# A change to a kernel

A Trainium2 kernel in raw Bass for eight cores. Each change is traced through the code before it is run; then its result is given, and at the end why.

## The inputs

From the reference program:

~~~python
D_MODEL = 1024
BATCH = 8
SEQ = 2048
DEPTH = 1
GRID_W = 64
CTX_LEN = 256
CONV_W = 512
CONV_K = 3
N_HEADS = 8
N_KV_HEADS = 2
HEAD_DIM = 64
ATT_W = N_HEADS * HEAD_DIM
KV_W = N_KV_HEADS * HEAD_DIM
WINDOW = 128
BLOCK = 128
ROPE_BASE = 10000.0
N_GROUPS = 4
EXPERTS_PER_GROUP = 8
N_EXPERTS = N_GROUPS * EXPERTS_PER_GROUP
TOP_K = 2
EXPERT_FF = 256
N_MOD = 6
NORM_EPS = 1e-6
NEG_INF = -1e30
IN_SIZES = (CONV_W, CONV_W, CONV_W, ATT_W, KV_W, KV_W, D_MODEL, D_MODEL)
IN_COLS = sum(IN_SIZES)
KV_OFF = 3 * CONV_W + ATT_W
kernel_name = 'hybrid_shortconv_swa_hmoe_dit_block'
def setup_inputs(seed: int = 0) -> dict:
    key = jax.random.key(seed)
    ks = jax.random.split(key, 24)
    f32 = jnp.float32
    D = D_MODEL
    def nrm(k, shape, scale):
        return jax.random.normal(k, shape, f32) * scale
    return {
        'x': nrm(ks[0], (BATCH, SEQ, D), 1.0),
        'c': nrm(ks[1], (BATCH, D), 1.0),
        'ctx': nrm(ks[2], (BATCH, CTX_LEN, D), 1.0),
        'c_ctx': nrm(ks[3], (D,), 1.0),
        'w_ada': nrm(ks[4], (DEPTH, D, N_MOD * D), 0.5 * D ** -0.5),
        'b_ada': nrm(ks[5], (DEPTH, N_MOD * D), 0.02),
        'norm1_g': 1.0 + nrm(ks[6], (DEPTH, D), 0.01),
        'w_in': nrm(ks[7], (DEPTH, D, IN_COLS), D ** -0.5),
        'w_conv': nrm(ks[8], (DEPTH, CONV_K, CONV_W), CONV_K ** -0.5),
        'b_conv': nrm(ks[9], (DEPTH, CONV_W), 0.02),
        'w_a': nrm(ks[10], (DEPTH, CONV_W, D), CONV_W ** -0.5),
        'w_b': nrm(ks[11], (DEPTH, ATT_W, D), ATT_W ** -0.5),
        'sink': nrm(ks[12], (DEPTH, N_HEADS), 0.5),
        'w_o': nrm(ks[13], (DEPTH, D, D), D ** -0.5),
        'norm2_g': 1.0 + nrm(ks[14], (DEPTH, D), 0.01),
        'w_group': nrm(ks[15], (DEPTH, D, N_GROUPS), D ** -0.5),
        'b_group': nrm(ks[16], (DEPTH, N_GROUPS), 0.01),
        'w_router': nrm(ks[17], (DEPTH, D, N_EXPERTS), D ** -0.5),
        'b_router': nrm(ks[18], (DEPTH, N_EXPERTS), 0.01),
        'w_up': nrm(ks[19], (DEPTH, N_EXPERTS, D, 2 * EXPERT_FF), D ** -0.5),
        'w_down': nrm(ks[20], (DEPTH, N_EXPERTS, EXPERT_FF, D), EXPERT_FF ** -0.5),
        'final_g': 1.0 + nrm(ks[21], (D,), 0.01),
    }
~~~

## The kernel

This version passes the check below. Parts that the changes do not touch are left out, as marked.

~~~python
# ... lines 1 to 3 stand in the diff
import concourse.mybir as mybir
from concourse.bass_utils import run_bass_kernel_spmd
F32 = mybir.dt.float32
BF16 = mybir.dt.bfloat16
I32 = mybir.dt.int32
ALU = mybir.AluOpType
AF = mybir.ActivationFunctionType
AX = mybir.AxisListType
L = 2048
CTX = 256
D = 1024
NE = 32
BIG = 1.0e30
CAP = 256
# ... lines 18 to 24 stand in the diff
    ENGS = ("pe", "act", "dve", "pool", "sp")
    PAGE = 64
    def __init__(self, nc, stack):
        self.nc = nc
        self.stack = stack
        self.ops = []
# ... lines 31 to 36 left out
    def _dsem(self, key):
        if key not in self.dsems:
            self.dsems[key] = self.stack.enter_context(self.nc.semaphore("dsem_%d" % len(self.dsems)))
# ... lines 40 to 62 left out
        if x.tensor.name.startswith("ps"):
# ... lines 64 to 71 left out
    def op(self, eng, fn, reads=(), writes=(), dma=None):
        oid = len(self.ops)
        deps = set()
        rc = set()
        for r in reads:
            rc.update(self.cells(r))
        wc = set()
        for w in writes:
            wc.update(self.cells(w))
        for c in rc:
            w = self.wr.get(c)
            if w is not None:
                deps.add(w)
            if c[0].startswith("ps"):
                deps.update(v for k, v in self.rd.get(c, {}).items() if k != eng)
        for c in wc:
            w = self.wr.get(c)
            if w is not None:
                deps.add(w)
            r = self.rd.get(c)
            if r:
                deps.update(r.values())
        tag = ("d", oid) if dma is not None else eng
        self.ops.append(dict(eng=eng, fn=fn, deps=deps, dma=dma, sig=False, seg=self.seg))
        for c in rc:
            if c not in wc:
                self.rd.setdefault(c, {})[tag] = oid
        for c in wc:
            self.wr[c] = oid
            self.rd[c] = {}
        return oid
    def emit(self, between):
        ops = self.ops
# ... lines 105 to 129 left out
        for o in ops:
# ... lines 131 to 140 left out
            for k, v in need.items():
# ... lines 142 to 144 left out
                waits.append((k, v))
            prog[o["seg"]][e].append((waits, o))
# ... lines 147 to 155 left out
        for sg in range(nseg):
            with nc.Block() as block:
                for e in self.ENGS:
                    lst = prog[sg][e]
# ... lines 160 to 162 left out
                    def body(eng, lst=lst, fin=fin):
                        for waits, o in lst:
                            for k, v in waits:
                                eng.wait_ge(semof(k), v)
                            ins = o["fn"](eng)
# ... lines 168 to 170 left out
                        for k, v in fin:
                            eng.wait_ge(semof(k), v)
                    dict(pe=block.tensor, act=block.scalar, dve=block.vector, pool=block.gpsimd, sp=block.sync)[e](body)
            if sg < nseg - 1:
                between[sg]()
def build_program():
    nc = bass.Bass("TRN2", target_bir_lowering=False)
# ... lines 178 to 185 stand in the diff
    wmoe_d = DIN("wmoe", [NE * 128, 6144]); rc_d = DIN("rconst", [128, RC_N]); um_d = DIN("um", [128, 128])
    c2_d = DIN("c2", [128, L]); s2_d = DIN("s2", [128, L]); id_d = DIN("ident", [128, 128])
    m01_d = DIN("m01", [128, 256])
    pm_d = DIN("pm", [128, 128])
    h2_d = nc.dram_tensor("h2_rows", [L, D], BF16).ap()
    wc16_d = nc.dram_tensor("w_cast", [NE * 384, 2080], BF16).ap()
    acc_d = nc.dram_tensor("acc_rows", [L, D], F32).ap()
    list_d = nc.dram_tensor("slot_list", [NE * L, 2], I32).ap()
    out_d = nc.dram_tensor("out", [L, D], F32, kind="ExternalOutput").ap()
    with ExitStack() as st:
        def SB(n, s, dt):
            return st.enter_context(nc.sbuf_tensor("s_" + n, list(s), dt))
        NBYTES = 203264
        BT = SB("B", [128, NBYTES // 2], BF16)
        def rg(off, n, dt=BF16):
            es = 2 if dt == BF16 else 4
            v = BT[:, off // 2:(off + n * es) // 2]
            return v if dt == BF16 else v.bitcast(dt)
        O_HT, O_WS, O_QO, O_UC, O_MT, O_KV, O_CS, O_PB, O_TM, O_MD, O_W3 = (
            0, 36864, 61440, 77824, 94272, 127040, 147776, 155968, 168256, 178560, 194944)
        assert all(o % 64 == 0 for o in (O_UC, O_MT, O_KV, O_CS, O_PB, O_TM, O_MD, O_W3))
        HT = rg(O_HT, 8 * 2304).rearrange("p (k n) -> p k n", k=8)
# ... lines 208 to 210 left out
        cvT = rg(O_UC, 8192).rearrange("p (j n) -> p j n", j=4)
        wof = rg(O_UC, 8192).rearrange("p (k n) -> p k n", k=8)
        mT = rg(O_MT, 16384).rearrange("p (k n) -> p k n", k=8)
        cvf = rg(O_MT, 8192, F32).rearrange("p (j n) -> p j n", j=4)
        xs8 = [rg(O_MT + i * 4096, 1024, F32) for i in range(8)]
        kT = rg(O_KV, 4608).rearrange("p (a n) -> p a n", a=2)
        Vx = rg(O_KV + 9216, 5760).rearrange("p (t n) -> p t n", n=320)
        C2 = rg(O_CS, 2048); S2 = rg(O_CS + 4096, 2048)
        mslot = rg(O_PB, 4096); junk = rg(O_PB + 8192, 1024); fill = rg(O_PB + 10240, 512, I32)
        Pbs = [rg(O_PB + i * 6144, 3072).rearrange("p (t n) -> p t n", n=512) for i in range(2)]
        tmpA = [rg(O_TM + i * 2048, 512, F32) for i in range(2)]
# ... lines 222 to 229 stand in the diff
        wcs = SB("wcs", [128, 12], F32); bcs = SB("bcs", [128, 4], F32)
        ccs = SB("ccs", [128, 16], F32); scb = SB("scb", [128, 8, 2], BF16)
# ... lines 232 to 237 stand in the diff
        posi = SB("posi", [128, 32], I32)
        ovt = SB("ovt", [128, NOV * 3], I32); ovn = SB("ovn", [128, 1], I32)
        sil = [rg(O_TM + i * 2048, 512, F32) for i in range(2)]
        actT = [rg(O_TM + 4096 + i * 1024, 512).rearrange("p (f n) -> p f n", f=2) for i in range(2)]
        dnr = [SB("dnr%d" % i, [128, 256], F32) for i in range(2)]
        ps = [st.enter_context(nc.psum_tensor("ps%d" % i, [128, 512], F32)) for i in range(8)]
        psb = [p[:, :].bitcast(BF16) for p in ps]
        S = Sched(nc, st)
# ... lines 246 to 252 left out
        def TT(out, a, b, op, eng="dve", xr=()):
            S.op(eng, lambda e: e.tensor_tensor(out=out, in0=a, in1=b, op=op), aps(a, b) + list(xr), [out])
        def TS(out, a, s1, s2, op0, op1=None, eng="dve"):
            if op1 is None:
                S.op(eng, lambda e: e.tensor_scalar(out=out, in0=a, scalar1=s1, scalar2=None, op0=op0), aps(a, s1), [out])
            else:
                S.op(eng, lambda e: e.tensor_scalar(out=out, in0=a, scalar1=s1, scalar2=s2, op0=op0, op1=op1), aps(a, s1, s2), [out])
        def STT(out, a, s, b, op0, op1):
            S.op("dve", lambda e: e.scalar_tensor_tensor(out=out, in0=a, scalar=s, in1=b, op0=op0, op1=op1), aps(a, s, b), [out])
        def RED(out, a, op):
            S.op("dve", lambda e: e.tensor_reduce(out=out, in_=a, axis=AX.X, op=op), [a], [out])
        def CP(out, a, eng="dve"):
            S.op(eng, lambda e: e.tensor_copy(out=out, in_=a), [a], [out])
        def RCP(out, a):
            S.op("dve", lambda e: e.reciprocal(out=out, in_=a), [a], [out])
        def MS(out, v, eng="dve"):
            S.op(eng, lambda e: e.memset(out, v), [], [out])
        def ACT(out, a, func, scale=None, bias=None, accum=None):
            kw = {}
            if scale is not None:
                kw["scale"] = scale
            if bias is not None:
                kw["bias"] = bias
            if accum is not None:
                kw["accum_out"] = accum
            S.op("act", lambda e: e.activation(out=out, in_=a, func=func, **kw), aps(a, scale, bias), aps(out, accum))
        def MM(lst):
            def fn(e):
                ins = None
                for (o, l, r, s0, s1) in lst:
                    ins = e.matmul(o, lhsT=l, rhs=r, start=s0, stop=s1)
                return ins
            S.op("pe", fn, [l for (_, l, _, _, _) in lst] + [r for (_, _, r, _, _) in lst], [o for (o, _, _, _, _) in lst])
        def TR(lst):
            def fn(e):
                ins = None
                for (o, i_) in lst:
                    ins = e.transpose(o, i_, identb[:])
                return ins
            S.op("pe", fn, [i_ for (_, i_) in lst] + [identb[:]], [o for (o, _) in lst])
        def gdma(out, in_, rd, wr, key):
            S.op("pool", lambda e: e.dma_start(out=out, in_=in_), rd, wr, dma=key)
        def sdma(out, in_, rd, wr, key):
# ... lines 296 to 307 stand in the diff
        def ws_load(i, src, n=4096):
            gdma(WSr[i][:, 0:n], src, [], [WSr[i][:, 0:n]], ("ws", i))
        def win_load(i, w):
# ... lines 311 to 313 left out
        sdma(ccs[:], cc_d, [], [ccs[:]], "c0")
        sdma(bad1[:], bada1_d, [], [bad1[:]], "c1")
        sdma(ng1s[:], ng1_d, [], [ng1s[:]], "c2")
        gdma(identb[:], id_d, [], [identb[:]], "c3")
        for n in range(3):
# ... lines 319 to 324 stand in the diff
        sdma(brtb[:], brt_d.partition_broadcast(128), [], [brtb[:]], "c7")
        sdma(rc[:], rc_d, [], [rc[:]], "c8")
        def x_load(t):
            src_d = x_d[t * 128:(t + 1) * 128, :] if t < 16 else ctx_d[(t - 16) * 128:(t - 15) * 128, :]
            sdma(xs8[t % 8], src_d, [], [xs8[t % 8]], ("xs", t % 8))
        for t in range(8):
            x_load(t)
        ACT(scb[:, :, :].rearrange("p k s -> p (k s)"), ccs[:], AF.Silu)
        Vx5 = Vx.rearrange("p t (b n) -> p t b n", n=64)
        for bi in (0, 2, 4):
            MS(Vx5[:, :, bi, :], 1.0, "pool")
# ... lines 336 to 341 stand in the diff
        payf = pay[:].bitcast(F32).rearrange("p (c two) -> p c two", two=2)
        CP(pay2[:, :, 0], rc[:, RC_ID:RC_N])
        psm = ps[7]
        mload = [WSr[0], WSr[1], WSr[2], mslot]
        def mod1_chunk(n):
            w = mload[n].rearrange("p (k n) -> p k n", n=512)
            lst = []
            for j in range(4):
                col = (n * 4 + j) * 2
                for k in range(8):
                    lst.append((psm[:, col:col + 2], w[:, k, j * 128:(j + 1) * 128], scb[:, k, :], k == 0, k == 7))
# ... lines 353 to 368 stand in the diff
                xn = xn4[t % 4]
                TS(xn, xs8[t % 8], rstd[:, t:t + 1], None, ALU.mult)
                if t + 8 < 18:
                    x_load(t + 8)
                TR([(psb[GB[g][k // 2]][:, (k % 2) * 512 + i * 128:(k % 2) * 512 + (i + 1) * 128], xn[:, k * 128:(k + 1) * 128]) for k in range(8)])
        def s0_ev(g):
            n = len(GT[g]) * 128
            c0 = GT[g][0] * 128
            c = 0 if g < 4 else 1
            for k in range(8):
                src = psb[GB[g][k // 2]][:, (k % 2) * 512:(k % 2) * 512 + n]
                dst = HT[:, k, c0:c0 + n]
                sc = A1[:, 2 * k + c:2 * k + c + 1]; bi = B1[:, 2 * k + c:2 * k + c + 1]
                if (k // 2) % 2 == 0:
                    ACT(dst, src, AF.Identity, scale=sc, bias=bi)
                else:
                    TS(dst, src, sc, bi, ALU.mult, ALU.add)
        def m2_load(n):
# ... lines 387 to 395 stand in the diff
            MM([(ps[bA][:], wsl[:, k, wcol:wcol + 128], HT[:, k, t0:t0 + 512], k == 0, k == 7) for k in range(8)])
            ACT(qraws[ui % 2], ps[bA][:], AF.Copy)
            return lambda: rope_fin(ui, c, dst, bA, bB)
        def rope_fin(ui, c, dst, bA, bB):
            t0 = c * 512
            MM([(ps[bB][:], pmb[:], qraws[ui % 2], True, True)])
            TT(tmpA[ui % 2], ps[bA][:], C2[:, t0:t0 + 512], ALU.mult)
            TT(tmpB[ui % 2], ps[bB][:], S2[:, t0:t0 + 512], ALU.mult)
            TT(dst, tmpA[ui % 2], tmpB[ui % 2], ALU.add)
# ... lines 405 to 417 left out
        def v_group(g, bk):
            lst = []
# ... lines 420 to 432 left out
        TT(B1[:], psm[:, 0:32], bad1[:], ALU.add)
        STT(A1[:], B1[:, 16:32], 1.0, ng1s[:], ALU.add, ALU.mult)
        win_load(0, W_Q)
        win_load(1, W_CX0)
        gdma(pmb[:], pm_d, [], [pmb[:]], "c9")
        gdma(C2, c2_d, [], [C2], "c10")
        gdma(S2, s2_d, [], [S2], "c11")
# ... lines 440 to 446 stand in the diff
        for g in range(1, 5):
            if g + 1 < 5:
                s0_stats(g + 1)
# ... lines 450 to 452 left out
        for hf in range(2):
            sdma(list_d.rearrange("(q p n) o -> q p (n o)", p=128, q=2)[hf], fill, [fill], [("listfill", hf)], ("lf", hf))
# ... lines 455 to 458 left out
        for kvh in range(2):
            bk = (6, 7)[kvh]
# ... lines 461 to 475 left out
        def cx_unit(j, c):
# ... lines 477 to 481 left out
            MM([(ps[bA][:], w[:, k, (2 * jj) * 128:(2 * jj + 1) * 128], HT[:, k, c * 512:(c + 1) * 512], k == 0, k == 7) for k in range(8)])
            MM([(ps[bB][:], w[:, k, (2 * jj + 1) * 128:(2 * jj + 2) * 128], HT[:, k, c * 512:(c + 1) * 512], k == 0, k == 7) for k in range(8)])
            ACT(tmpA[u], ps[bA][:], AF.Copy)
            TT(ucv[:, j, 1 + c * 512:1 + (c + 1) * 512], ps[bB][:], tmpA[u], ALU.mult)
        def conv(j, c):
            o0 = c * 512
            dst = cv32(j, c)
            ACT(dst, ucv[:, j, o0:o0 + 512], AF.Identity, scale=wcs[:, j * 3:j * 3 + 1], bias=bcs[:, j:j + 1])
            STT(dst, ucv[:, j, o0 + 1:o0 + 513], wcs[:, j * 3 + 1:j * 3 + 2], dst, ALU.mult, ALU.add)
            STT(dst, ucv[:, j, o0 + 2:o0 + 514], wcs[:, j * 3 + 2:j * 3 + 3], dst, ALU.mult, ALU.add)
# ... lines 492 to 500 stand in the diff
                if c >= 1:
                    conv(j, c - 1)
                if c == 3 or (j == 1 and c == 1):
                    n = _m2n[0]
                    _m2n[0] += 1
# ... lines 506 to 518 stand in the diff
                MM([(ps[bk][:], w8(0)[:, k, j * 128:(j + 1) * 128], HT[:, k, c * 512:(c + 1) * 512], k == 0, k == 7) for k in range(8)])
                TT(cvT[:, j, c * 512:(c + 1) * 512], ps[bk][:], cv32(j, c), ALU.mult)
            if j == 0:
# ... lines 522 to 527 stand in the diff
            kts = []
            if n > 0:
                kts.append(((n - 1) * 128, n - 1, 0))
            kts.append((n * 128, n, None))
            if n < 15:
                kts.append(((n + 1) * 128, n + 1, 1))
            kts.append((2048, 16, None)); kts.append((2176, 17, None))
            return dict(n=n, kvh=kvh, kts=kts, Pb=Pbs[pbi], i=pbi, qc0=n * 128)
        _sb = [0]
        def att_scores(u, p0):
# ... lines 538 to 543 left out
            lst = []
# ... lines 545 to 556 left out
        def att_pv(u):
# ... lines 558 to 560 left out
            lst = []
# ... lines 562 to 583 left out
        for i in range(33):
            if i < 32:
# ... lines 586 to 591 left out
                MM(gl)
                ACT(tmpA[i % 2], ps[6][:], AF.Tanh, scale=0.5)
                att_scores(u, 4)
                MM(yl)
                STT(mT[:, oc, c * 512:(c + 1) * 512], tmpA[i % 2], 1.0, ps[7][:], ALU.add, ALU.mult)
            if i >= 1:
# ... lines 598 to 676 stand in the diff
        def bc(i, n):
            return sm[:, i, :].unsqueeze(2).to_broadcast([128, 4, n])
        def onehot(dst, src, mi):
            TT(dst, src, bc(mi, 32), ALU.is_equal)
            TT(dst, dst, t32, ALU.mult)
            RED(sm[:, 9, :], dst, ALU.max)
            TT(dst, dst, bc(9, 32), ALU.is_equal)
        lkeys = [("list", t, k) for t in range(16) for k in range(2)]
        def route(q):
            lg = lgb[q % 2]
# ... lines 687 to 693 left out
            TT(r_gm, r_gm, bc(1, 4), ALU.is_equal)
            TS(r_gm, r_gm, BIG, -BIG, ALU.mult, ALU.add)
            TT(r_ml.rearrange("p t (g n) -> p t g n", n=8), lge.rearrange("p t (g n) -> p t g n", n=8),
               r_gm.unsqueeze(3).to_broadcast([128, 4, 4, 8]), ALU.add)
            RED(sm[:, 2, :], r_ml, ALU.max)
            onehot(r_k1, r_ml, 2)
            STT(r_ml2, r_k1, -BIG, r_ml, ALU.mult, ALU.add)
            RED(sm[:, 3, :], r_ml2, ALU.max)
            TT(sm[:, 5, :], sm[:, 3, :], sm[:, 2, :], ALU.subtract)
            ACT(sm[:, 5, :], sm[:, 5, :], AF.Exp)
# ... lines 704 to 713 stand in the diff
            TT(sm[:, 6, :], sm[:, 6, :], sm[:, 4, :], ALU.mult)
# ... lines 715 to 725 stand in the diff
                RED(r_pf[:, k * 4:(k + 1) * 4], r_ml, ALU.add)
            CP(posi[:, q * 8:(q + 1) * 8], r_pf)
            for k in range(2):
                for i in range(4):
                    t = q * 4 + i
                    pc = posi[:, q * 8 + k * 4 + i:q * 8 + k * 4 + i + 1]
                    pp = pay2[:, k * 16 + t, :]
                    S.op("pool", lambda e, pc=pc, pp=pp: e.indirect_dma_start(
# ... lines 734 to 740 stand in the diff
            return wx[s][:, 0:4096].rearrange("p (k n) -> p k n", n=512)
        def wdn_v(s):
            return wx[s][:, 4096:6144].rearrange("p (f n) -> p f n", n=1024)
        NS = NE + NST
        def wload(s):
            if s >= NS:
                return
            b = s % NB
            if s >= NE:
                c = (s - NE) * 3
                ix = ovt[:, c:c + 1]
                S.op("pool", lambda e: e.indirect_dma_start(
                    out=wx[b], out_offset=None, in_=wmoe_d, in_offset=bass.IndirectOffsetOnAxis(ap=ix, axis=0),
# ... lines 754 to 788 stand in the diff
        for c in range(2, 8):
            STT(oc_, r_cnt, float(CAP * c), oc_, ALU.is_gt, ALU.add)
        CP(cum, oc_)
        for d in (1, 2, 4, 8, 16):
            CP(cut, cum)
            TT(cum[:, d:32], cut[:, d:32], cut[:, 0:32 - d], ALU.add)
        CP(ovn[:], cum[:, 31:32])
        TT(cmp_, cum.unsqueeze(1).to_broadcast([128, 15, 32]), jj15.unsqueeze(2).to_broadcast([128, 15, 32]), ALU.is_le)
        RED(ej, cmp_, ALU.add)
        TT(cmw, cmp_, oc_.unsqueeze(1).to_broadcast([128, 15, 32]), ALU.mult)
# ... lines 799 to 809 left out
        NG = 3
        xg = [[rg(O_KV + (2 * i + h) * 2048, 1024) for h in range(2)] for i in range(NG)]
        xgT = [rg(O_KV + 12288 + i * 4096, 2048).rearrange("p (k n) -> p k n", n=256) for i in range(2)]
# ... lines 813 to 824 left out
        def gather(s):
# ... lines 826 to 828 left out
            for h in range(2):
                col, _ = idx_col(s, h)
# ... lines 831 to 833 left out
        def scatter(s):
# ... lines 835 to 841 left out
            for h in range(2):
                col, _ = idx_col(s, h)
                S.op("pool", lambda e, h=h, col=col: e.indirect_dma_start(
                    out=acc_d, out_offset=bass.IndirectOffsetOnAxis(ap=col, axis=0), in_=yb[i][h], in_offset=None,
                    bounds_check=bnd(L - 1), oob_is_err=False, compute_op=ALU.add), [col, yb[i][h]] + before, [("accw", s, h)], dma=("yb", i, h))
# ... lines 847 to 860 stand in the diff
                lst = []
                for j in range(2):
                    c0 = (2 * q + j) * 128
                    for k in range(8):
                        lst.append((ps[UB[q]][:, j * 256:(j + 1) * 256], wup_v(b)[:, k, c0:c0 + 128], xgT[i][:, k, :], k == 0, k == 7))
                MM(lst)
            ACT(sil[i], ps[UB[0]][:], AF.Silu)
            TT(actT[i][:, :, :].rearrange("p f n -> p (f n)"), ps[UB[1]][:], sil[i], ALU.mult)
        def st_down(s):
            i = s % 2; b = s % NB
            for h in range(2):
                for n in range(2):
                    bk = DB[2 * h + n]
# ... lines 874 to 894 left out
        S.seg = 1
        gsem = [st.enter_context(nc.semaphore("gp%d" % i)) for i in range(11)]
        def rest():
            n = nc.values_load(ovn[0:1, 0:1], min_val=0, max_val=NOV, skip_runtime_bounds_check_because="a count of at most NOV by its sum")
            with nc.If(n > NST):
                cnt_ = [0] * len(gsem)
                q0, q1, q2, q3, q4, q5, q6, sp_, sa_, sv_, ss_ = range(11)
                def up(ins, i, v=1):
                    cnt_[i] += v
                    ins.then_inc(gsem[i], v)
                def wt(eng, i):
                    eng.wait_ge(gsem[i], cnt_[i])
                g = nc.gpsimd
                for j in range(NST, NOV):
# ... lines 909 to 917 left out
                    for eng in (g, nc.vector):
                        wt(eng, q5)
                        wt(eng, q6)
                    for h, q in ((0, q1), (1, q2)):
                        up(g.indirect_dma_start(out=xg[0][h], out_offset=None, in_=h2_d,
                                                in_offset=bass.IndirectOffsetOnAxis(ap=lov[:, 2 * h:2 * h + 1], axis=0),
                                                bounds_check=bnd(L - 1), oob_is_err=False), q, 16)
                    for h, q in ((0, q1), (1, q2)):
                        wt(nc.tensor, q)
                        for k in range(8):
# ... lines 928 to 934 stand in the diff
                        for jj in range(2):
                            c0 = (2 * q + jj) * 128
                            for k in range(8):
                                ins = nc.tensor.matmul(ps[UB[q]][:, jj * 256:(jj + 1) * 256], lhsT=wup_v(0)[:, k, c0:c0 + 128], rhs=xgT[0][:, k, :], start=k == 0, stop=k == 7)
                    up(ins, sp_)
                    wt(nc.scalar, sp_)
                    up(nc.scalar.activation(out=sil[0], in_=ps[UB[0]][:], func=AF.Silu), sa_)
                    wt(nc.vector, sa_)
                    wt(nc.vector, sp_)
                    up(nc.vector.tensor_tensor(out=actT[0][:, :, :].rearrange("p f n -> p (f n)"), in0=ps[UB[1]][:], in1=sil[0], op=ALU.mult), sv_)
# ... lines 945 to 956 left out
                    for h, q in ((0, q3), (1, q4)):
                        up(g.indirect_dma_start(out=acc_d, out_offset=bass.IndirectOffsetOnAxis(ap=lov[:, 2 * h:2 * h + 1], axis=0), in_=yb[0][h], in_offset=None,
                                                bounds_check=bnd(L - 1), oob_is_err=False, compute_op=ALU.add), q, 16)
                    for q in (q3, q4):
                        for eng in (g, nc.vector, nc.scalar, nc.tensor, nc.sync):
                            wt(eng, q)
        accd = [("accw", s, h) for s in range(NS) for h in range(2)] + [("acc", t) for t in range(16)]
        xf = [rg(i * 4096, 1024, F32) for i in range(16)]
        junk2 = rg(O_KV, 1024)
# ... lines 966 to 976 stand in the diff
            if t < 16:
                fin_tile(t)
            if t >= 1:
                fin_out(t - 1)
        S.emit([rest])
# ... lines 982 to 1019 left out
def _moe_layout(w_up, w_down):
    up = w_up.reshape(NE, 8, 128, 512).transpose(0, 2, 1, 3).reshape(NE * 128, 4096)
    dn = w_down.reshape(NE, 2, 128, D).transpose(0, 2, 1, 3).reshape(NE * 128, 2048)
    return np.ascontiguousarray(np.concatenate([up, dn], axis=1))
def _win_layout(w):
    b0, cg0, xin0, q0, k0, v0, ga0, gb0 = 0, 512, 1024, 1536, 2048, 2176, 2304, 3328
# ... lines 1026 to 1030 left out
    return wkv, np.ascontiguousarray(np.concatenate([_rows(s) for s in slots], axis=0))
_NC_CACHE = {}
def kernel(x, c, ctx, c_ctx, w_ada, b_ada, norm1_g, w_in, w_conv, b_conv, w_a, w_b, sink, w_o,
           norm2_g, w_group, b_group, w_router, b_router, w_up, w_down, final_g):
    f = lambda a: np.ascontiguousarray(np.asarray(a, dtype=np.float32))
# ... lines 1036 to 1040 left out
    rc, um = _route_consts()
    wkv, win = _win_layout(f(w_in)[0])
    w_ada0 = f(w_ada)[0]
    b_ada0 = f(b_ada)[0]
# ... lines 1045 to 1052 stand in the diff
        wa=_rows(f(w_a)[0]), wb=_rows(f(w_b)[0]), wo=_rows(f(w_o)[0]),
        sinkp=np.ascontiguousarray(f(sink)[0][[0, 2, 1, 3, 4, 6, 5, 7]].reshape(1, 8)),
        wrt=_rows(np.concatenate([f(w_group)[0], f(w_router)[0]], axis=1)),
        brt=np.ascontiguousarray(np.concatenate([f(b_group)[0], f(b_router)[0]], axis=0)),
# ... lines 1057 to 1068 left out
~~~

## The check

Each version is built for the chip and then run in the instruction-level simulator with its race detector on. The run must end, and the outputs must be finite and agree with the reference within bounds. A version can fail by a data race, a semaphore race, a deadlock, NaN or inf, wrong values, a read of memory that it has not written, or a refusal by the build. The simulator fills memory that was never written with NaN and refuses most reads of bytes that still belong to an earlier tile.

## Change 1, to the kernel above

~~~diff
--- before.py
+++ after.py
@@ -1,3 +1,4 @@
+import math
 from contextlib import ExitStack
 import numpy as np
 import concourse.bass as bass
@@ -18,7 +19,7 @@
 NOV = 15
 NST = 2
 OOB = float(1 << 20)
-NPC = 10
+NPC = 18
 W_Q, W_CX0, W_CX1, W_B, W_GA0, W_GA1, W_GB0, W_GB1 = range(8)
 RC_HP, RC_T32, RC_T4, RC_J, RC_E, RC_P, RC_ID, RC_N = 0, 30, 62, 66, 96, 128, 129, 161
 class Sched:
@@ -178,8 +179,8 @@
     def DIN(n, s):
         return nc.dram_tensor(n, list(s), F32, kind="ExternalInput").ap()
     x_d = DIN("x", [L, D]); ctx_d = DIN("ctx", [CTX, D]); cc_d = DIN("cc", [128, 16])
-    wada_d = DIN("wada", [12 * 128, 4096]); bada1_d = DIN("bada1", [128, 32]); bada2_d = DIN("bada2", [4096])
-    ng1_d = DIN("ng1", [128, 16]); ng2_d = DIN("ng2", [D]); fg_d = DIN("fg", [D])
+    wada_d = DIN("wada", [12 * 128, 4096]); bada1_d = DIN("bada1", [128, 32]); bada2_d = DIN("bada2", [2048])
+    bada2c_d = DIN("bada2c", [128, 32]); ng1_d = DIN("ng1", [128, 16]); ng2c_d = DIN("ng2c", [128, 16]); fg_d = DIN("fg", [D])
     wkv_d = DIN("wkv", [128, 8 * 384]); win_d = DIN("win", [8 * 128, 4096]); wc_d = DIN("wc", [128, 12]); bc_d = DIN("bc", [128, 4])
     wa_d = DIN("wa", [128, 4096]); wb_d = DIN("wb", [128, 4096]); wo_d = DIN("wo", [128, 8192])
     sink_d = DIN("sinkp", [1, 8]); wrt_d = DIN("wrt", [128, 288]); brt_d = DIN("brt", [36])
@@ -222,8 +223,11 @@
         tmpB = [rg(O_TM + 4096 + i * 2048, 512, F32) for i in range(2)]
         qraws = [rg(O_TM + 8192 + i * 1024, 512) for i in range(2)]
         xn4 = [rg(O_TM + i * 2048, 1024) for i in range(4)]
-        MD = rg(O_MD, 4096, F32)
-        G1b = MD[:, 0:1024]; B2b = MD[:, 1024:2048]; A2b = MD[:, 2048:3072]; G2b = MD[:, 3072:4096]
+        MD = rg(O_MD, 2048, F32)
+        G1b = MD[:, 0:1024]; G2b = MD[:, 1024:2048]
+        O_FR = O_MD + 8192
+        wrtf = rg(O_FR, 288, F32).rearrange("p (k n) -> p k n", n=36)
+        wrtr = rg(O_FR + 1152, 288).rearrange("p (k n) -> p k n", n=36)
         identb = SB("identb", [128, 128], BF16); pmb = SB("pmb", [128, 128], BF16); m01 = SB("m01", [128, 256], BF16)
         umb = SB("umb", [128, 128], BF16); onesb = SB("onesb", [128, 128], BF16)
         esb = SB("esb", [128, 8], F32)
@@ -232,6 +236,8 @@
         bad1 = SB("bad1", [128, 32], F32); ng1s = SB("ng1s", [128, 16], F32)
         B1 = SB("B1", [128, 32], F32); A1 = SB("A1", [128, 16], F32)
         stat = SB("stat", [128, 128], F32)
+        bad2 = SB("bad2", [128, 32], F32); ng2s = SB("ng2s", [128, 16], F32)
+        B2 = SB("B2", [128, 32], F32); A2 = SB("A2", [128, 16], F32); B2h = SB("B2h", [128, 32], BF16)
         wrt = SB("wrt", [128, 8, 36], BF16); brtb = SB("brtb", [128, 36], F32)
         rc = SB("rc", [128, RC_N], F32)
         slst = SB("slst", [128, 128], I32); lov = SB("lov", [128, 4 * NST], I32); pay = SB("pay", [128, 64], I32)
@@ -296,12 +302,13 @@
             S.op("sp", lambda e: e.dma_start(out=out, in_=in_), rd, wr, dma=key)
         def expert_of(s):
             return (s % 4) * 8 + s // 4
-        _pc = [NE - NPC]
+        PRE = list(range(3, 11)) + list(range(12, 12 + 2 * (NPC - 8), 2))
+        _pc = [0]
         def precast(n):
             for _ in range(n):
-                s = _pc[0]
-                if s >= NE:
+                if _pc[0] >= NPC:
                     return
+                s = PRE[_pc[0]]
                 _pc[0] += 1
                 r0 = expert_of(s) * 128
                 gdma(wc16_d[r0 * 3:r0 * 3 + 384, 0:2048], wmoe_d[r0:r0 + 128, :].rearrange("p (a n) -> (p a) n", a=3), [], [("pc", s)], ("pc", s % 4))
@@ -319,6 +326,8 @@
             ws_load(n, wada_d[n * 128:(n + 1) * 128, :])
         gdma(mslot, wada_d[3 * 128:4 * 128, :], [], [mslot], "ms")
         ws_load(3, wkv_d, 3072)
+        sdma(bad2[:], bada2c_d, [], [bad2[:]], "c16")
+        sdma(ng2s[:], ng2c_d, [], [ng2s[:]], "c17")
         sdma(wcs[:], wc_d, [], [wcs[:]], "c4")
         sdma(bcs[:], bc_d, [], [bcs[:]], "c5")
         sdma(esb[:], sink_d.rearrange("a b -> (a b)").partition_broadcast(128), [], [esb[:]], "c6")
@@ -336,6 +345,7 @@
         MS(onesb[:], 1.0, "pool")
         MS(ucv[:, :, 0:1], 0.0, "pool")
         MS(ucv[:, :, 2049:2050], 0.0, "pool")
+        MS(stat[:, 104:106], 1e-6)
         MS(fill, int(OOB))
         MS(lov[:], int(OOB))
         pay2 = pay[:].rearrange("p (c two) -> p c two", two=2)
@@ -353,16 +363,16 @@
             MM(lst)
         ss = stat[:, 0:20]; rstd = stat[:, 20:40]; ss2 = stat[:, 40:56]; rstd2 = stat[:, 56:72]
         ss3 = stat[:, 72:88]; rstd3 = stat[:, 88:104]
+        RD = 1.0 / math.sqrt(D)
         def rs_calc(dst, src):
-            TS(dst, src, 1.0 / D, 1e-6, ALU.mult, ALU.add)
-            ACT(dst, dst, AF.Sqrt)
+            ACT(dst, src, AF.Sqrt, bias=stat[:, 105:106])
             RCP(dst, dst)
         GT = [list(range(g * 4, min(g * 4 + 4, 18))) for g in range(5)]
         GB = [(0, 1, 2, 3), (4, 5, 6, 0), (1, 2, 3, 4), (5, 6, 0, 1), (2, 3, 4, 5)]
         def s0_stats(g):
             tl = GT[g]
             for t in tl:
-                ACT(junk, xs8[t % 8], AF.Square, accum=ss[:, t:t + 1])
+                ACT(junk, xs8[t % 8], AF.Square, scale=RD, accum=ss[:, t:t + 1])
             rs_calc(rstd[:, tl[0]:tl[-1] + 1], ss[:, tl[0]:tl[-1] + 1])
         def s0_tr(g):
             for i, t in enumerate(GT[g]):
@@ -387,9 +397,29 @@
             gdma(mslot, wada_d[(4 + n) * 128:(5 + n) * 128, :], [], [mslot], "ms")
         def m2_chunk(n, bk):
             w = mslot.rearrange("p (k n) -> p k n", n=512)
+            if 2 <= n < 6:
+                lst = []
+                for j in range(4):
+                    for k in range(8):
+                        lst.append((ps[bk][:, 2 * j:2 * j + 2], w[:, k, j * 128:(j + 1) * 128], scb[:, k, :], k == 0, k == 7))
+                MM(lst)
+                c0 = (n - 2) * 8
+                TT(B2[:, c0:c0 + 8], ps[bk][:, 0:8], bad2[:, c0:c0 + 8], ALU.add)
+                return
             MM([(ps[bk][:], scb[:, k, 0:1].to_broadcast([128, 128]), w[:, k, :], k == 0, k == 7) for k in range(8)])
-            dst = MD[:, n * 512:(n + 1) * 512]
+            c0 = n * 512 if n < 2 else 1024 + (n - 6) * 512
+            dst = MD[:, c0:c0 + 512]
             TT(dst, ps[bk][:], dst, ALU.add)
+        def router_fold(bk):
+            STT(A2[:], B2[:, 16:32], 1.0, ng2s[:], ALU.add, ALU.mult)
+            CP(B2h[:, 0:16], B2[:, 0:16])
+            TT(B2h[:, 16:32], B2[:, 0:16], B2h[:, 0:16], ALU.subtract)
+            CP(wrtr, wrtf)
+            for k in range(8):
+                TS(wrt[:, k, :], wrtf[:, k, :], A2[:, 2 * k:2 * k + 1], None, ALU.mult)
+            MM([(ps[bk][:, 0:36], B2h[:, h * 16 + 2 * k:h * 16 + 2 * k + 1].to_broadcast([128, 128]), wrtr[:, k, :], h == 0 and k == 0, h == 1 and k == 7)
+                for h in range(2) for k in range(8)])
+            TT(brtb[:], ps[bk][:, 0:36], brtb[:], ALU.add)
         def rope_unit(ui, wsl, wcol, c, dst, banks, half_bank=None):
             bA, bB = banks
             t0 = c * 512
@@ -440,7 +470,7 @@
         sdma(MD, bada2_d.partition_broadcast(128), [], [MD], "c12")
         m2_load(0)
         gdma(m01[:], m01_d, [], [m01[:]], "c13")
-        gdma(wrt[:, :, :].rearrange("p k n -> p (k n)"), wrt_d, [], [wrt[:]], "c14")
+        sdma(rg(O_FR, 288, F32), wrt_d, [], [wrtf], "c14")
         gdma(umb[:], um_d, [], [umb[:]], "c15")
         s0_ev(0)
         s0_tr(1)
@@ -492,9 +522,6 @@
         def cv32(j, c):
             return rg(O_MT + (j * 4 + c) * 2048, 512, F32)
         _m2n = [2]
-        qn = [tmpB[0], tmpB[1]]
-        for h in range(2):
-            sdma(qn[h], ng2_d[h * 512:(h + 1) * 512].partition_broadcast(128), [], [qn[h]], ("ngb", h))
         for j in range(4):
             for c in range(4):
                 cx_unit(j, c)
@@ -506,13 +533,12 @@
                     m2_chunk(n, 6)
                     m2_load(n + 1)
                     if n == 5:
-                        for h in range(2):
-                            ngb = qn[h]
-                            STT(A2b[:, h * 512:(h + 1) * 512], A2b[:, h * 512:(h + 1) * 512], 1.0, ngb, ALU.add, ALU.mult)
+                        router_fold(7)
             conv(j, 3)
             if j == 1:
                 ws_load(1, wa_d)
-            precast(1)
+            if j == 3:
+                precast(1)
         for j in range(4):
             for c in range(4):
                 bk = (j * 4 + c) % 6
@@ -522,6 +548,7 @@
                 m2_chunk(7, 7)
             if j == 1:
                 win_load(2, W_GA1)
+                precast(1)
         ws_load(0, wb_d)
         S.op("act", lambda e: e.activation(out=esb[:], in_=esb[:], func=AF.Exp), [esb[:]], [esb[:]])
         def att_unit(n, kvh, pbi):
@@ -598,79 +625,74 @@
                 att_pv(units[i - 1])
             if i == 16:
                 win_load(3, W_GB0)
-            if i % 5 == 1 and i < 28:
+            if i % 3 == 1 and i < 30:
                 precast(1)
         win_load(1, W_GB1)
-        NXS = 9
-        xw = [rg(O_KV + i * 4096, 1024, F32) for i in range(3)] + [rg(O_WS + i * 4096, 1024, F32) for i in range(6)]
+        O_XW = [O_WS + 16384, O_WS + 20480, O_FR, O_FR + 4096, O_KV + 32768, O_KV + 36864] + [O_KV + 12288 + i * 4096 for i in range(4)]
+        NXS = len(O_XW)
+        xw = [rg(o, 1024, F32) for o in O_XW]
         def xw_load(t):
-            sdma(xw[t % NXS], x_d[t * 128:(t + 1) * 128, :], [], [xw[t % NXS]], ("xw", t % NXS))
+            if t < 16:
+                sdma(xw[t % NXS], x_d[t * 128:(t + 1) * 128, :], [], [xw[t % NXS]], ("xw", t % NXS))
         wos = rg(O_KV, 8192, F32)
         sdma(wos, wo_d, [], [wos], "wos")
+        for t in range(6):
+            xw_load(t)
         TS(G1b, G1b, 0.5, None, ALU.mult)
         wb_v = WSr[0].rearrange("p (k n) -> p k n", n=1024)
         gbw = [w8(3), w8(1)]
-        for i in range(32):
+        def gb_unit(i):
             oc, c = i % 8, i // 8
-            b0 = (2 * i) % 8
+            b0 = (2 * i) % 4
             MM(gate_g(gbw[oc // 4], oc, c, b0 + 1))
             MM(gate_y(wb_v, oc, c, b0, qT))
             ACT(tmpA[i % 2], ps[b0 + 1][:], AF.Tanh, scale=0.5)
             tb = qraws[i % 2]
             STT(tb, tmpA[i % 2], 1.0, ps[b0][:], ALU.add, ALU.mult)
             TT(mT[:, oc, c * 512:(c + 1) * 512], mT[:, oc, c * 512:(c + 1) * 512], tb, ALU.add)
-            if 4 <= i < 12:
-                k = i - 4
-                TT(wof[:, k, :], wos[:, k * 1024:(k + 1) * 1024], G1b, ALU.mult)
-            if i == 12:
-                for t in range(3):
-                    xw_load(t)
-        NH = 6
-        nt2 = [rg(O_KV + 12288 + i * 4096, 1024, F32) for i in range(2)]
-        hrow = [rg(O_KV + 20480 + i * 2048, 1024) for i in range(NH)]
-        h2T = [rg(O_KV + 32768 + i * 2048, 1024).rearrange("p (k n) -> p k n", n=128) for i in range(3)]
-        _tm = [O_TM]
+        NH = 4
+        hrow = [rg(O_KV + i * 2048, 1024) for i in range(NH)]
+        h2T = [rg(O_KV + 8192 + i * 2048, 1024).rearrange("p (k n) -> p k n", n=128) for i in range(2)]
+        lgb = [rg(O_KV + 28672 + i * 576, 144, F32).rearrange("p (t n) -> p t n", n=36) for i in range(2)]
+        _tm = [O_TM + 4096]
         def tf(n, dt=F32):
             o = _tm[0]
             _tm[0] += n * (2 if dt == BF16 else 4)
             assert _tm[0] <= O_MD
             return rg(o, n, dt)
-        lgb = [tf(144).rearrange("p (t n) -> p t n", n=36) for _ in range(2)]
+        r_cnt = tf(32)
         r_ml, r_k1, r_ml2, r_k2, r_rb = [tf(128).rearrange("p (t n) -> p t n", n=32) for _ in range(5)]
         r_gsh, r_gm = [tf(16).rearrange("p (t n) -> p t n", n=4) for _ in range(2)]
         sm = tf(48).rearrange("p (a t) -> p a t", t=4)
         r_mk = tf(128, BF16)
-        r_pf = tf(8); r_cnt = tf(32)
-        _tm[0] = max(_tm[0], O_TM + 6144)
+        r_pf = tf(8)
+        assert _tm[0] <= O_TM + 8192
+        _tm[0] = O_TM + 6144
         oc_, cum, cut = tf(32), tf(32), tf(32)
         cmp_ = tf(480).rearrange("p (j n) -> p j n", n=32)
         ej, xj, cj, ok_ = tf(16)[:, 0:15], tf(16)[:, 0:15], tf(16)[:, 0:15], tf(16)[:, 0:15]
         tj, tv = tf(32)[:, 0:30], tf(48)[:, 0:45]
-        cmw = rg(O_KV + 12288, 480, F32).rearrange("p (j n) -> p j n", n=32)
+        cmw = rg(O_KV + 29888, 480, F32).rearrange("p (j n) -> p j n", n=32)
         def wo_mm(t):
             xb = xw[t % NXS]
+            b0 = 4 if t < 12 else (0, 2, 4, 0)[t - 12]
             for h in range(2):
-                bk = (2 * t + h) % 4
+                bk = b0 + h
                 MM([(ps[bk][:], mT[:, k, t * 128:(t + 1) * 128], wof[:, k, h * 512:(h + 1) * 512], k == 0, k == 7) for k in range(8)])
                 TT(xb[:, h * 512:(h + 1) * 512], ps[bk][:], xb[:, h * 512:(h + 1) * 512], ALU.add)
             sdma(acc_d[t * 128:(t + 1) * 128, :], xb, [xb], [("acc", t)], ("acc", t % NXS))
-        def wo_rs1(t):
-            TS(rstd2[:, t:t + 1], ss2[:, t:t + 1], 1.0 / D, 1e-6, ALU.mult, ALU.add)
-            ACT(rstd2[:, t:t + 1], rstd2[:, t:t + 1], AF.Sqrt)
-        def wo_norm(t):
-            RCP(rstd2[:, t:t + 1], rstd2[:, t:t + 1])
-            STT(nt2[t % 2], xw[t % NXS], rstd2[:, t:t + 1], A2b, ALU.mult, ALU.mult)
-            TT(hrow[t % NH], nt2[t % 2], B2b, ALU.add, eng="pool")
-            sdma(h2_d[t * 128:(t + 1) * 128, :], hrow[t % NH], [hrow[t % NH]], [("h2d", t)], ("hrow", t % NH))
-        def wo_sq(t):
-            ACT(hrow[t % NH], xw[t % NXS], AF.Square, accum=ss2[:, t:t + 1])
+            hr = hrow[t % NH]
+            ACT(hr, xb, AF.Square, scale=RD, accum=ss2[:, t:t + 1])
+            rs_calc(rstd2[:, t:t + 1], ss2[:, t:t + 1])
+            ACT(hr, xb, AF.Copy, scale=rstd2[:, t:t + 1])
+            sdma(h2_d[t * 128:(t + 1) * 128, :], hr, [hr], [("h2d", t)], ("hrow", t % NH))
+            xw_load(t + NXS)
         def n2_tr(t):
-            bk = 4 + t % 2
-            TR([(psb[bk][:, k * 128:(k + 1) * 128], hrow[t % NH][:, k * 128:(k + 1) * 128]) for k in range(8)])
-            ACT(h2T[t % 3], psb[bk].rearrange("p (k n) -> p k n", n=128), AF.Copy)
+            TR([(psb[6][:, k * 128:(k + 1) * 128], hrow[t % NH][:, k * 128:(k + 1) * 128]) for k in range(8)])
+            ACT(h2T[t % 2], psb[6].rearrange("p (k n) -> p k n", n=128), AF.Copy)
         def n2_router(t):
-            bk = 6
-            MM([(ps[bk][:, (t % 4) * 36:(t % 4 + 1) * 36], h2T[t % 3][:, k, :], wrt[:, k, :], k == 0, k == 7) for k in range(8)])
+            bk = 7
+            MM([(ps[bk][:, (t % 4) * 36:(t % 4 + 1) * 36], h2T[t % 2][:, k, :], wrt[:, k, :], k == 0, k == 7) for k in range(8)])
             TT(lgb[(t // 4) % 2][:, t % 4, :], ps[bk][:, (t % 4) * 36:(t % 4 + 1) * 36], brtb[:], ALU.add)
         t32 = rc[:, RC_T32:RC_T4].unsqueeze(1).to_broadcast([128, 4, 32])
         t4 = rc[:, RC_T4:RC_J].unsqueeze(1).to_broadcast([128, 4, 4])
@@ -704,10 +726,10 @@
             onehot(r_k2, r_ml2, 3)
             TT(r_mk.rearrange("p (t n) -> p t n", n=32), r_k1, r_k2, ALU.add)
             b = 7
-            lst = [(ps[b][:, 0:128], umb[:], r_mk, True, False)]
+            lst = [(ps[b][:, 192:320], umb[:], r_mk, True, False)]
             for d in range(1, 4):
-                lst.append((ps[b][:, d * 32:128], onesb[:], r_mk[:, 0:128 - d * 32], False, d == 3))
-            lst += [(ps[b][:, 128:160], onesb[:], r_mk[:, d * 32:(d + 1) * 32], d == 0, d == 3) for d in range(4)]
+                lst.append((ps[b][:, 192 + d * 32:320], onesb[:], r_mk[:, 0:128 - d * 32], False, d == 3))
+            lst += [(ps[b][:, 320:352], onesb[:], r_mk[:, d * 32:(d + 1) * 32], d == 0, d == 3) for d in range(4)]
             MM(lst)
             RED(sm[:, 4, :], r_gsh, ALU.add)
             TS(sm[:, 6, :], sm[:, 5, :], 1.0, None, ALU.add)
@@ -715,11 +737,11 @@
             RCP(payf[:, q * 4:q * 4 + 4, 1], sm[:, 6, :])
             TT(payf[:, 16 + q * 4:16 + q * 4 + 4, 1], payf[:, q * 4:q * 4 + 4, 1], sm[:, 5, :], ALU.mult)
             if q == 0:
-                CP(r_rb, ps[b][:, 0:128].rearrange("p (t n) -> p t n", n=32))
-                CP(r_cnt, ps[b][:, 128:160])
+                CP(r_rb, ps[b][:, 192:320].rearrange("p (t n) -> p t n", n=32))
+                CP(r_cnt, ps[b][:, 320:352])
             else:
-                TT(r_rb, ps[b][:, 0:128].rearrange("p (t n) -> p t n", n=32), r_cnt.unsqueeze(1).to_broadcast([128, 4, 32]), ALU.add)
-                TT(r_cnt, ps[b][:, 128:160], r_cnt, ALU.add)
+                TT(r_rb, ps[b][:, 192:320].rearrange("p (t n) -> p t n", n=32), r_cnt.unsqueeze(1).to_broadcast([128, 4, 32]), ALU.add)
+                TT(r_cnt, ps[b][:, 320:352], r_cnt, ALU.add)
             STT(r_rb, r_rb, 32.0, rc[:, RC_E:RC_P].unsqueeze(1).to_broadcast([128, 4, 32]), ALU.mult, ALU.add)
             for k, rk in enumerate((r_k1, r_k2)):
                 TT(r_ml, r_rb, rk, ALU.mult)
@@ -734,7 +756,7 @@
                         out=list_d, out_offset=bass.IndirectOffsetOnAxis(ap=pc, axis=0), in_=pp, in_offset=None,
                         bounds_check=bnd(NE * L - 1), oob_is_err=False),
                         [pc, pp, ("listfill", 0), ("listfill", 1)], [("list", t, k)], dma=("disp", q))
-        O_WX = [0, 12288, 24576, 61440, O_MT, O_MT + 12288, O_UC, 36864, 49152]
+        O_WX = [0, 12288, 24576, 61440, 36864, O_FR, 49152, 73728, 86016, 98304, 110592]
         NB = len(O_WX)
         wx = [rg(o, 6144) for o in O_WX]
         def wup_v(s):
@@ -754,35 +776,50 @@
                     bounds_check=bnd(NE * 128 - 1), oob_is_err=False), [ix], [wx[b]], dma=("wx", b))
                 return
             r0 = expert_of(s) * 128
-            if s >= NE - NPC:
+            if s in PRE:
                 sdma(wx[b].rearrange("p (a n) -> p a n", a=3), wc16_d[r0 * 3:r0 * 3 + 384, 0:2048].rearrange("(p a) n -> p a n", a=3),
                      [("pc", s)], [wx[b]], ("wxs", b))
             else:
                 gdma(wx[b], wmoe_d[r0:r0 + 128, :], [], [wx[b]], ("wx", b))
-        for t in range(3, NXS):
-            xw_load(t)
-        for t in range(22):
-            if 1 <= t < 17:
-                wo_rs1(t - 1)
-            if t < 16:
-                wo_mm(t)
-            if 1 <= t < 17:
-                wo_norm(t - 1)
-            if t < 16:
-                wo_sq(t)
-            if 3 <= t < 19:
-                n2_tr(t - 3)
-            if 4 <= t < 20:
-                n2_router(t - 4)
-                if (t - 4) % 4 == 3:
-                    route((t - 4) // 4)
-            if 1 <= t and t - 1 + NXS < 16:
-                xw_load(t - 1 + NXS)
-            if t in (9, 11, 13, 15):
-                wload((t - 9) // 2)
-        for s_ in range(4, NB):
+        for i in range(32):
+            gb_unit(i)
+            if i < 8:
+                TT(wof[:, i, :], wos[:, i * 1024:(i + 1) * 1024], G1b, ALU.mult)
+            if i == 8:
+                for t in range(6, NXS):
+                    xw_load(t)
+            if i >= 10 and i % 2 == 0:
+                n2_tr((i - 10) // 2)
+            if i >= 9 and i % 2 == 1:
+                if i >= 11:
+                    n2_router((i - 11) // 2)
+                    if (i - 11) // 2 % 4 == 3:
+                        route((i - 11) // 8)
+                wo_mm((i - 9) // 2)
+            if i in (2, 7, 12, 16, 20, 24):
+                precast(1)
+        for s_ in range(5):
             wload(s_)
-        sdma(slst[:, :].rearrange("p (h e) -> p h e", h=2), list_d[0:CAP * NE, :].rearrange("(h p e) o -> p h (e o)", h=2, p=128), lkeys, [slst[:]], "lst")
+        n2_tr(11)
+        wo_mm(12)
+        n2_router(11)
+        wo_mm(13)
+        route(2)
+        n2_tr(12)
+        wo_mm(14)
+        n2_router(12)
+        n2_tr(13)
+        wo_mm(15)
+        n2_router(13)
+        n2_tr(14)
+        n2_router(14)
+        n2_tr(15)
+        n2_router(15)
+        route(3)
+        for s_ in range(5, NB):
+            wload(s_)
+        S.op("act", lambda e: e.dma_start(out=slst[:, :].rearrange("p (h e) -> p h e", h=2), in_=list_d[0:CAP * NE, :].rearrange("(h p e) o -> p h (e o)", h=2, p=128)), lkeys, [slst[:]], dma="lst")
+        ACT(stat[:, 104:105], stat[:, 104:105], AF.Silu)
         jj15 = rc[:, RC_J:RC_E].rearrange("p (j h) -> p j h", h=2)[:, :, 0]
         hp15 = rc[:, RC_HP:RC_HP + 30].rearrange("p (j h) -> p j h", h=2)
         TS(oc_, r_cnt, float(CAP), None, ALU.is_gt)
@@ -847,14 +884,15 @@
         TB = (0, 1); UB = (2, 3); DB = (4, 5, 6, 7)
         def st_T(s):
             i = s % 2
-            for h in range(2):
-                TR([(psb[TB[h]][:, k * 128:(k + 1) * 128], xg[s % NG][h][:, k * 128:(k + 1) * 128]) for k in range(8)])
-                src = psb[TB[h]].rearrange("p (k n) -> p k n", n=128)
-                dst = xgT[i][:, :, h * 128:(h + 1) * 128]
-                if h == 0:
-                    ACT(dst, src, AF.Copy)
-                else:
-                    CP(dst, src)
+            for q in range(2):
+                TR([(psb[TB[q]][:, (k % 4) * 256 + h * 128:(k % 4) * 256 + (h + 1) * 128], xg[s % NG][h][:, k * 128:(k + 1) * 128])
+                    for k in range(4 * q, 4 * q + 4) for h in range(2)])
+                for k in range(4 * q, 4 * q + 4):
+                    src = psb[TB[q]][:, (k % 4) * 256:(k % 4 + 1) * 256]
+                    if q == 0:
+                        ACT(xgT[i][:, k, :], src, AF.Identity, scale=A2[:, 2 * k:2 * k + 1], bias=B2[:, 2 * k:2 * k + 1])
+                    else:
+                        TS(xgT[i][:, k, :], src, A2[:, 2 * k:2 * k + 1], B2[:, 2 * k:2 * k + 1], ALU.mult, ALU.add)
         def st_up(s):
             i = s % 2; b = s % NB
             for q in range(2):
@@ -928,7 +966,9 @@
                             ins = nc.tensor.transpose(psb[TB[h]][:, k * 128:(k + 1) * 128], xg[0][h][:, k * 128:(k + 1) * 128], identb[:])
                         up(ins, sp_)
                         wt(nc.scalar, sp_)
-                        up(nc.scalar.activation(out=xgT[0][:, :, h * 128:(h + 1) * 128], in_=psb[TB[h]].rearrange("p (k n) -> p k n", n=128), func=AF.Copy), sa_)
+                        for k in range(8):
+                            up(nc.scalar.activation(out=xgT[0][:, k, h * 128:(h + 1) * 128], in_=psb[TB[h]][:, k * 128:(k + 1) * 128], func=AF.Identity,
+                                                    scale=A2[:, 2 * k:2 * k + 1], bias=B2[:, 2 * k:2 * k + 1]), sa_)
                     wt(nc.tensor, sa_)
                     wt(nc.tensor, q0)
                     for q in range(2):
@@ -966,11 +1006,9 @@
         for t in range(16):
             sdma(xf[t], acc_d[t * 128:(t + 1) * 128, :], accd, [xf[t]], ("xf", t))
         def fin_tile(t):
-            ACT(junk2, xf[t], AF.Square, accum=ss3[:, t:t + 1])
-            TS(rstd3[:, t:t + 1], ss3[:, t:t + 1], 1.0 / D, 1e-6, ALU.mult, ALU.add)
-            ACT(rstd3[:, t:t + 1], rstd3[:, t:t + 1], AF.Sqrt)
+            ACT(junk2, xf[t], AF.Square, scale=RD, accum=ss3[:, t:t + 1])
+            rs_calc(rstd3[:, t:t + 1], ss3[:, t:t + 1])
         def fin_out(t):
-            RCP(rstd3[:, t:t + 1], rstd3[:, t:t + 1])
             STT(xf[t], xf[t], rstd3[:, t:t + 1], FG, ALU.mult, ALU.mult)
             sdma(out_d[t * 128:(t + 1) * 128, :], xf[t], [xf[t]], [("out", t)], ("out", t % 4))
         for t in range(17):
@@ -1045,8 +1083,8 @@
     col2 = lambda v: np.ascontiguousarray(np.repeat(v.reshape(-1, 128).T[:, :, None], 2, axis=2).reshape(128, -1))
     shared = dict(
         wada=np.ascontiguousarray(np.concatenate([_rows(w_ada0[:, n * 512:(n + 1) * 512]) for n in range(12)], axis=0)),
-        bada1=col2(b_ada0[:2048]), bada2=np.ascontiguousarray(b_ada0[2048:]),
-        ng1=col2(f(norm1_g)[0]), ng2=f(norm2_g)[0], fg=f(final_g),
+        bada1=col2(b_ada0[:2048]), bada2=np.ascontiguousarray(np.concatenate([b_ada0[2048:3072], b_ada0[5120:]])),
+        bada2c=col2(b_ada0[3072:5120]), ng1=col2(f(norm1_g)[0]), ng2c=col2(f(norm2_g)[0]), fg=f(final_g),
         wkv=wkv, win=win,
         wc=np.ascontiguousarray(f(w_conv)[0].T.reshape(4, 128, 3).transpose(1, 0, 2).reshape(128, 12)),
         bc=np.ascontiguousarray(f(b_conv)[0].reshape(4, 128).T),
~~~

### Trace

1. Hunks in order.
 - `import math`; `NPC` goes from 10 to 18.
 - `bada2` shrinks to 2048; `bada2c` and `ng2c` appear.
 - `MD` halves, and `O_FR` = 178560+8192 = 186752 holds `wrtf`/`wrtr`. New tensors: `bad2, ng2s, B2, A2, B2h`.
 - `PRE` list and `precast`; loads c16 and c17; `MS(stat[:, 104:106], 1e-6)`.
 - `rs_calc` uses an ACT bias, and Square uses `scale=RD`.
 - `m2_chunk` has a column form; `router_fold` is new; c14 moves to `sdma`; the `qn` loads go.
 - Precast call sites move.
 - `xw` gets ten slots; `gb_unit`, `wo_mm`, `n2_*` and `route` are interleaved; router and route share bank 7.
 - `wx` has 11 slots; `lst` moves to the ACT queue.
 - `st_T` and the overflow path now modulate; the final norm and host arrays follow.

2. SBUF space. `BT` is 203264. The small matrices from identb to onesb take 1536, esb 32, wcs/bcs/ccs/scb 160, bad1/ng1s/B1/A1 384, stat 512, wrt 576, brtb 144, rc 644, slst 512, lov 32, pay 256, posi 128, ovt/ovn 184, dnr 2048. That is 210412. The additions are 128+64+128+64+64 = 448, giving 210860, plus about 120 of padding. The Trainium skill's SBUF page gives about 208 KiB usable, 212992 bytes. It fits by about 2 KB, if lines 208-210 hold only views.

3. Does every `s in PRE` get cast before its load? `PRE` is 3..10 (8) plus 12,14,..,30 (10), so 18. Calls: one at j==3 of the first loop, one at j==1 of the second, i=1,4,..,28 in attention (10), and six in the gb loop. The sum is 18, all before `wload(0)`. Each load reads `("pc", s)`, so no unwritten cast row is read.

4. Keys `("pc", s % 4)`: residues 0 and 2 now carry seven casts each, with distinct tokens. Can one wait be met by another cast's increments? The version before had 22, 26 and 30 on one key with distinct tokens too, but that does not decide it. The value and ordering logic is in lines 105-144, left out. This stays a small residual risk.

5. Column modulation. For n=2..5, output column 2j of chunk n lands at `c0=(n-2)*8`, so the feature block is (n-2)*4+j, matching `col2(b_ada0[3072:5120])`. Shift is columns 0:16 and scale 16:32; `A2=(scale+1)*ng2s`. Chunks 0,1 go to `G1b` and 6,7 to 1024.. of MD, which agrees with `bada2` = concat of [2048:3072] and [5120:]. Groups in one bank run one after another, so a later `first_mm` clears bits, never a finished sum's data.

6. `router_fold(7)` at n==5: `_m2n` gives n=2 (j0), 3 and 4 (j1), 5 (j2), 6 (j3). Chunks 2..5 are done by then. `wrtf` came by c14 as fp32 to fp32, legal on SP. `B2h` high plus low parts times `wrtr` adds B2·w to `brtb`, and `wrt` becomes A2·w. With `h2` = x·rstd this equals the old logits algebraically, with the same number of bf16 roundings on the operands. No use before definition: `n2_router` comes much later.

7. `rs_calc`: Square of x·RD accumulates the mean, and Sqrt with bias `stat[:, 105:106]` adds 1e-6. The MS precedes all uses. ACT now reads its own accumulator in the next ACT, a same-engine RAW. `deps.add(w)` records it for any engine; whether a wait follows is in left-out lines 131-140. The DVE chains of the passing code depend on the same recorded edge. The preload Silu rewrites only column 104, never the bias.

8. gb loop order. i=0..7 finish c=0 and scale `wof[i]`. `wo_mm(0)` runs at i=9, `wo_mm(4)` at i=17 (c=1 done at 15), `wo_mm(8)` at 25 (done at 23), `wo_mm(11)` at 31; 12..15 follow the loop. `n2_tr(t)` at i=10+2t follows `wo_mm(t)` at 9+2t; `n2_router(t)` at 11+2t follows it. Routes 0 and 1 occur at i=17 and 25, 2 and 3 afterwards, each after its fourth router. `hrow` has four slots and each transpose precedes `wo_mm(t+4)`.

9. Memory in that loop. `wos` is 127040..159808; `xw` slots 4,5 start at 159808, and slots 6..9 lie in `wos` but load at i==8, after its last read. `hrow` and `h2T` fill +0..12288 of O_KV and are first written at i≥9. `lgb` is +28672..29824, right after xw[9]; `cmw` is +29888..31808. Routing temps occupy O_TM+4096..7392, clear of `tmpA` and `qraws`. xw 0,1 lie on WSr[2], not in `gbw`. xw 2 replaces the consumed router weights. All these are `BT` slices, whose accesses `cells` records.

10. PSUM. gb uses 0-3, `wo_mm` 4,5 then (0,2,4,0), `n2_tr` 6, router and route 7 with columns 0..143 and 192..351. Is PE writing bank 7 while DVE reads other columns? The passing code already wrote four router column groups in bank 6 amid DVE reads, and `op` adds edges between readers on different engines for `ps` cells, which points to bank cells. The cell lines after 62 are left out. In `route` the 192:320 group ends before the 320:352 `start` clears bits.

11. `wx` slots: 0-36864 (three), 36864, 49152, 61440, then 73728 to 122880 in steps of 12288, and 186752..199040. None overlap each other or `MD`'s 178560..186752. Slots 0-4 load after the gb loop, when HT, qT and wb are dead; mT, wof and xw slots load after `wo_mm(15)`. Could a left-out buffer (`FG`, `yb`) sit in 199040's predecessor or 118848..122880? Those lines are not printed.

12. `st_T`: bank q receives k=4q..4q+3, each 256 bf16 columns, 1024 in all, one bank. ACT and DVE read different banks, with `A2`/`B2` column 2k. In `rest`, eight ACT increments per h are counted by `up`, and `wt(nc.tensor, sa_)` waits for all 16 new ones, so PE reads complete `xgT`.

13. `lst` on the ACT queue: the skill's DMA page makes ACT an HWDGE issuer, and it waits on `lkeys`. Copy with a per-partition scale is an ordinary ACTIVATE operand.

14. Weighing. No printed line produces a fault. Residual risks are hidden buffer placement and key ordering. The riskiest new access is the reuse of `wos` by xw 6..9, closed by `if i == 8` after `wof[7]` together with tracked cells. The forecast is that it passes.

Verdict before the run: it passes the check (chance of passing: 82 in 100).

### Result

The version passed the check. It also gave the right result on a Trainium2 chip.

## Why change 1 passed

A near version was refused by the build:

~~~text
AssertionError: tensor_scalar on nc.gpsimd: op0=add and op1=pow must each be one of bypass, add, subtract, mult, max, min, is_equal, is_gt, is_ge, is_le, is_lt, the Pool engine's TENSOR_SCALAR op set (neuron-cc: NCC_IXCG966 "Instruction engine check failed (Pool)"; a bit-vector op pair is a Vector-engine-only form there, NCC_IBIR766). not_equal and the bit-vector ops run on nc.vector.tensor_scalar; divide, pow, mod and abs_max on neither engine's tensor_scalar
  line 1017, in build_program: S.emit([rest])
  line 174, in emit: dict(pe=block.tensor, act=block.scalar, dve=block.vector, pool=block.gpsimd, sp=block.sync)[e](body)
  line 168, in body: ins = o["fn"](eng)
[cut]
~~~

From that version to this one:

~~~diff
--- before.py
+++ after.py
@@ -346,4 +346,5 @@
         MS(ucv[:, :, 0:1], 0.0, "pool")
         MS(ucv[:, :, 2049:2050], 0.0, "pool")
+        MS(stat[:, 104:106], 1e-6)
         MS(fill, int(OOB))
         MS(lov[:], int(OOB))
@@ -365,5 +366,6 @@
         RD = 1.0 / math.sqrt(D)
         def rs_calc(dst, src):
-            TS(dst, src, 1e-6, -0.5, ALU.add, ALU.pow, eng="pool")
+            ACT(dst, src, AF.Sqrt, bias=stat[:, 105:106])
+            RCP(dst, dst)
         GT = [list(range(g * 4, min(g * 4 + 4, 18))) for g in range(5)]
         GB = [(0, 1, 2, 3), (4, 5, 6, 0), (1, 2, 3, 4), (5, 6, 0, 1), (2, 3, 4, 5)]
~~~

The exposed place is `rs_calc`, which all three norms call. The near version wrote it as `TS(dst, src, 1e-6, -0.5, ALU.add, ALU.pow, eng="pool")`. Its message names the pair `op0=add and op1=pow`: `add` is in the Pool op set and `pow` is not, so the build stopped. The message adds that `pow` is on neither engine's `tensor_scalar`, so `eng="dve"` would also be refused. That rule comes from the message.

The passing lines avoid the power: `ACT(dst, src, AF.Sqrt, bias=stat[:, 105:106])`, then `RCP(dst, dst)` on the Vector engine. The Trainium skill's ScalarE page gives `func(scale * in + bias)` and takes reciprocals on VectorE. With `scale=RD` in the Square, `src` already holds the mean, so the result is 1/sqrt(mean + 1e-6).

The new bias operand needs a writer: `MS(stat[:, 104:106], 1e-6)` is recorded before the first `s0_stats`, and `ACT` lists the bias through `aps(a, scale, bias)`. The Silu preload rewrites column 104 only, so 105 keeps the epsilon for `fin_tile`. `ss3` and `rstd3` end at column 104, clear of it.

The trace in hindsight. The forecast was right. Step 7 decided it: it covers the lines that differ from the near version, the 1e-6 bias written first, column 105 untouched and the accumulator dependency recorded. It did not ask whether the engine accepts the op, which is what the near version failed on. Steps 4, 7, 10 and 11 rested on left-out lines: the shared `("pc", s % 4)` keys, same-engine waits, PSUM cells, and the places of `FG` and `yb`. Step 2's padding was a guess. The pass settles these for the checker in this build, space included; the separate chip run also gave the right result. Whether the check's inputs entered the `nc.If(n > NST)` path is not shown, so step 12's overflow part stays a code argument.

To carry over. When a norm's reciprocal root is rewritten or moved to another engine, check each ALU op against that engine's `tensor_scalar` set (`pow` is in neither set here), and check that a new bias column is written before its first read and not overwritten later.
